# Rework of the two-part residual join: square sums split over Pool, Vector and Tensor engines, with weight preparation and statistics matmuls rescheduled

A Trainium2 kernel in raw Bass, reviewed for correctness before it was run.

## The reference

~~~python
import math
import jax, jax.numpy as jnp
from jax import lax
import numpy as np
D_MODEL = 1024
BATCH = 1
SEQ = 256
DEPTH = 2
N_MIXERS = 2
N_META = 16
RMS_EPS = 1e-6
RET_HEADS = 4
RET_QK_DIM = D_MODEL // RET_HEADS
RET_V_DIM = 2 * D_MODEL // RET_HEADS
RET_CHUNK = 128
ROPE_BASE = 10000.0
LRU_WIDTH = D_MODEL
LRU_BLOCKS = 4
LRU_BLOCK_W = LRU_WIDTH // LRU_BLOCKS
LRU_C = 8.0
LRU_CONV_W = 4
LRU_CONV_LEFT = 2
FFN_HIDDEN = 3 * D_MODEL
FFN_CONV_W = 3
FFN_CONV_LEFT = 1
N_RET = (DEPTH + 1) // 2
N_LRU = DEPTH // 2
kernel_name = "hybrid_retention_rglru_convffn_encoder"
def rmsnorm(x, g):
    xf = x.astype(jnp.float32)
    y = xf * lax.rsqrt(jnp.mean(xf * xf, axis=-1, keepdims=True) + RMS_EPS)
    return (y * g.astype(jnp.float32)).astype(x.dtype)
def dwconv(x, w, b, left):
    K, C = w.shape
    y = lax.conv_general_dilated(
        x, w.astype(x.dtype)[:, None, :], window_strides=(1,),
        padding=[(left, K - 1 - left)], dimension_numbers=("NWC", "WIO", "NWC"),
        feature_group_count=C)
    return y + b.astype(x.dtype)
def rotary(x, pos):
    d = x.shape[-1]
    inv = ROPE_BASE ** (-jnp.arange(0, d, 2, dtype=jnp.float32) / d)
    ang = pos[:, None] * inv[None, :]
    cos = jnp.cos(ang)[None, :, None, :]
    sin = jnp.sin(ang)[None, :, None, :]
    x1, x2 = x[..., : d // 2], x[..., d // 2:]
    return jnp.concatenate([x1 * cos - x2 * sin, x2 * cos + x1 * sin], axis=-1)
def retention_one_direction(q, k, v, log_gamma, include_diag):
    B, H, Tp, dk = q.shape
    dv = v.shape[-1]
    C = RET_CHUNK
    N = Tp // C
    idx = jnp.arange(C, dtype=jnp.float32)
    diff = idx[:, None] - idx[None, :]
    mask = diff >= 0 if include_diag else diff > 0
    lg = log_gamma[:, None, None]
    intra_decay = jnp.where(mask[None], jnp.exp(lg * jnp.maximum(diff, 0.0)[None]), 0.0)
    q_decay = jnp.exp(log_gamma[:, None] * (idx + 1.0)[None])[..., None]
    k_decay = jnp.exp(log_gamma[:, None] * (C - 1.0 - idx)[None])[..., None]
    chunk_decay = jnp.exp(log_gamma * C)[:, None, None]
    def to_chunks(t):
        return t.reshape(B, H, N, C, t.shape[-1]).transpose(2, 0, 1, 3, 4)
    def body(R, inp):
        qc, kc, vc = inp
        s = jnp.einsum("bhid,bhjd->bhij", qc, kc) * intra_decay
        o = jnp.einsum("bhij,bhje->bhie", s, vc) + jnp.einsum("bhid,bhde->bhie", qc, R) * q_decay
        R = chunk_decay * R + jnp.einsum("bhjd,bhje->bhde", kc * k_decay, vc)
        return R, o
    R0 = jnp.zeros((B, H, dk, dv), jnp.float32)
    _, o = lax.scan(body, R0, (to_chunks(q), to_chunks(k), to_chunks(v)))
    return o.transpose(1, 2, 0, 3, 4).reshape(B, H, Tp, dv)
def retention_mixer(h, w_in, w_out, pos):
    B, T, _ = h.shape
    proj = h @ w_in
    q, k, v, g = jnp.split(proj, [D_MODEL, 2 * D_MODEL, 4 * D_MODEL], axis=-1)
    q = rotary(q.astype(jnp.float32).reshape(B, T, RET_HEADS, RET_QK_DIM), pos)
    k = rotary(k.astype(jnp.float32).reshape(B, T, RET_HEADS, RET_QK_DIM), pos) * (RET_QK_DIM ** -0.5)
    v = v.astype(jnp.float32).reshape(B, T, RET_HEADS, RET_V_DIM)
    pad = (-T) % RET_CHUNK
    def prep(t):
        return jnp.pad(t.transpose(0, 2, 1, 3), ((0, 0), (0, 0), (pad, 0), (0, 0)))
    q, k, v = prep(q), prep(k), prep(v)
    log_gamma = jnp.log1p(-jnp.exp2(-5.0 - jnp.arange(RET_HEADS, dtype=jnp.float32)))
    fwd = retention_one_direction(q, k, v, log_gamma, True)
    flip = lambda t: jnp.flip(t, axis=2)
    bwd = flip(retention_one_direction(flip(q), flip(k), flip(v), log_gamma, False))
    o = (fwd + bwd)[:, :, pad:].transpose(0, 2, 1, 3)
    mu = jnp.mean(o, axis=-1, keepdims=True)
    var = jnp.var(o, axis=-1, keepdims=True)
    o = ((o - mu) * lax.rsqrt(var + RMS_EPS)).reshape(B, T, RET_HEADS * RET_V_DIM)
    y = jax.nn.silu(g.astype(jnp.float32)) * o
    return y.astype(h.dtype) @ w_out
def rglru_one_direction(x, w_a, b_a, w_i, b_i, lam, reverse):
    B, T, R = x.shape
    xb = x.reshape(B, T, LRU_BLOCKS, LRU_BLOCK_W)
    ga = jnp.einsum("btnd,nde->btne", xb, w_a.astype(jnp.float32)).reshape(B, T, R) + b_a.astype(jnp.float32)
    gi = jnp.einsum("btnd,nde->btne", xb, w_i.astype(jnp.float32)).reshape(B, T, R) + b_i.astype(jnp.float32)
    r = jax.nn.sigmoid(ga)
    i = jax.nn.sigmoid(gi)
    log_a = -LRU_C * r * jax.nn.softplus(-lam.astype(jnp.float32))
    a = jnp.exp(log_a)
    u = jnp.sqrt(-jnp.expm1(2.0 * log_a)) * (i * x)
    def combine(e1, e2):
        a1, b1 = e1
        a2, b2 = e2
        return a1 * a2, a2 * b1 + b2
    _, hs = lax.associative_scan(combine, (a, u), reverse=reverse, axis=1)
    return hs
def rglru_mixer(h, w_in, conv_w, conv_b, w_a, b_a, w_i, b_i, lam, w_out):
    proj = h @ w_in
    gate, xr = jnp.split(proj, 2, axis=-1)
    xr = dwconv(xr, conv_w, conv_b, LRU_CONV_LEFT).astype(jnp.float32)
    y = (rglru_one_direction(xr, w_a[0], b_a[0], w_i[0], b_i[0], lam[0], False)
         + rglru_one_direction(xr, w_a[1], b_a[1], w_i[1], b_i[1], lam[1], True))
    y = y * jax.nn.gelu(gate.astype(jnp.float32), approximate=True)
    return y.astype(h.dtype) @ w_out
def conv_ffn(h, w_in, conv_w, conv_b, w_out):
    u = dwconv(h @ w_in, conv_w, conv_b, FFN_CONV_LEFT)
    val, gate = jnp.split(u, 2, axis=-1)
    return (jax.nn.gelu(gate, approximate=True) * val) @ w_out
def setup_inputs(seed: int = 0) -> dict:
    key = jax.random.key(seed)
    ks = jax.random.split(key, 20)
    D, R, F, NB, bw = D_MODEL, LRU_WIDTH, FFN_HIDDEN, LRU_BLOCKS, LRU_BLOCK_W
    nrm = jax.random.normal
    a0 = jax.random.uniform(ks[12], (N_LRU, 2, R), jnp.float32, 0.9, 0.999)
    p = a0 ** (1.0 / LRU_C)
    lam = jnp.log(p) - jnp.log1p(-p)
    return {
        "x": nrm(ks[0], (BATCH, SEQ, D), jnp.float32),
        "meta_tokens": nrm(ks[1], (N_META, D), jnp.float32),
        "norm_gains": 1.0 + 0.05 * nrm(ks[2], (DEPTH, 4, D), jnp.float32),
        "ret_w_in": nrm(ks[3], (N_RET, D, 6 * D), jnp.float32) * D ** -0.5,
        "ret_w_out": nrm(ks[4], (N_RET, 2 * D, D), jnp.float32) * (2 * D) ** -0.5,
        "lru_w_in": nrm(ks[5], (N_LRU, D, 2 * R), jnp.float32) * D ** -0.5,
        "lru_conv_w": nrm(ks[6], (N_LRU, LRU_CONV_W, R), jnp.float32) * LRU_CONV_W ** -0.5,
        "lru_conv_b": 0.01 * nrm(ks[7], (N_LRU, R), jnp.float32),
        "lru_w_a": nrm(ks[8], (N_LRU, 2, NB, bw, bw), jnp.float32) * bw ** -0.5,
        "lru_b_a": 0.01 * nrm(ks[9], (N_LRU, 2, R), jnp.float32),
        "lru_w_i": nrm(ks[10], (N_LRU, 2, NB, bw, bw), jnp.float32) * bw ** -0.5,
        "lru_b_i": 0.01 * nrm(ks[11], (N_LRU, 2, R), jnp.float32),
        "lru_lambda": lam,
        "lru_w_out": nrm(ks[13], (N_LRU, R, D), jnp.float32) * R ** -0.5,
        "ffn_w_in": nrm(ks[14], (DEPTH, D, 2 * F), jnp.float32) * D ** -0.5,
        "ffn_conv_w": nrm(ks[15], (DEPTH, FFN_CONV_W, 2 * F), jnp.float32) * FFN_CONV_W ** -0.5,
        "ffn_conv_b": 0.01 * nrm(ks[16], (DEPTH, 2 * F), jnp.float32),
        "ffn_w_out": nrm(ks[17], (DEPTH, F, D), jnp.float32) * F ** -0.5,
    }
def reference(x, meta_tokens, norm_gains, ret_w_in, ret_w_out, lru_w_in, lru_conv_w,
              lru_conv_b, lru_w_a, lru_b_a, lru_w_i, lru_b_i, lru_lambda, lru_w_out,
              ffn_w_in, ffn_conv_w, ffn_conv_b, ffn_w_out):
    B = x.shape[0]
    meta = jnp.broadcast_to(meta_tokens.astype(x.dtype)[None], (B, N_META, D_MODEL))
    h = jnp.concatenate([meta, x], axis=1)
    pos = jnp.arange(h.shape[1], dtype=jnp.float32)
    for i in range(DEPTH):
        g = norm_gains[i]
        j = i // N_MIXERS
        a = rmsnorm(h, g[0])
        if i % N_MIXERS == 0:
            m = retention_mixer(a, ret_w_in[j], ret_w_out[j], pos)
        else:
            m = rglru_mixer(a, lru_w_in[j], lru_conv_w[j], lru_conv_b[j], lru_w_a[j],
                            lru_b_a[j], lru_w_i[j], lru_b_i[j], lru_lambda[j], lru_w_out[j])
        h = h + rmsnorm(m, g[1])
        f = conv_ffn(rmsnorm(h, g[2]), ffn_w_in[i], ffn_conv_w[i], ffn_conv_b[i], ffn_w_out[i])
        h = h + rmsnorm(f, g[3])
    return h[:, N_META:]
_drawn_inputs = setup_inputs
def setup_inputs(seed=0):
    import zlib
    import numpy as np
    out = dict(_drawn_inputs(seed))
    spreads = {}
    factors = {'lru_b_a': 45.412, 'lru_b_i': 27.139, 'ffn_conv_b': 3.056}
    for name, (base, spread) in spreads.items():
        noise = np.random.default_rng([zlib.crc32(name.encode()), seed]).standard_normal(out[name].shape)
        drawn = base * np.exp(spread * noise) if base else spread * noise
        out[name] = __import__('jax').numpy.asarray(drawn.astype(out[name].dtype))
    for name, factor in factors.items():
        out[name] = (out[name] * factor).astype(out[name].dtype)
    return out
~~~

## The kernel before

This version passed the check below.

Parts that the change does not touch are left out, as marked.

~~~python
from contextlib import ExitStack
import concourse.bass as bass
from concourse import mybir
import numpy as np
F32 = mybir.dt.float32
F16 = mybir.dt.float16
ALU = mybir.AluOpType
ACTF = mybir.ActivationFunctionType
AX_X = mybir.AxisListType.X
P = 128
BANK = 512
EPS = 1e-6
W_SCALE = 2.0 ** 6
A_SCALE = 2.0 ** 4
UNSCALE = 1.0 / (W_SCALE * A_SCALE)
D = 1024
SEQ = 256
META = 16
T = SEQ + META
DT = D // P
HEADS = 4
FFN = 3 * D
FT = FFN // P
LRU_TAPS, LRU_LEFT = 4, 2
LRU_BLOCKS = 4
TOK_TILES = [(0, P), (P, P), (2 * P, T - 2 * P)]
NTT = len(TOK_TILES)
HEAD_V = 2 * D // HEADS
DECAY_W = 2 * P + T
KC = 8
CW = 512
SUB = 4
RET_IN = [3 * h for h in range(HEADS)]
RET_OUT = 3 * HEADS
FFN_CHUNKS = 2 * FFN // CW
FFN_OUT_K = FFN // (KC * P)
# ... lines 37 to 43 left out
CHUNKS = FFN1_OUT + 2 * FFN_OUT_K
PE_ORDER = (list(range(FFN0_OUT)) + FFN0_OUT_AT + [XR0, XR1, GT0, GT1, LRU_OUT, LRU_OUT + 1]
            + list(range(FFN1_IN, CHUNKS)))
RANK = {c: n for n, c in enumerate(PE_ORDER)}
RING = [c for c in PE_ORDER if c not in (FFN0_IN + 1, XR0, XR1, GT0, LRU_OUT + 1, FFN1_IN + 1)]
RING_RANK = {c: n for n, c in enumerate(RING)}
def ffn_out(layer, n):
    return FFN1_OUT + n if layer else FFN0_OUT_AT[n]
def used(c, q=SUB - 1):
# ... lines 53 to 55 left out
JOIN_ORDER = (2, 3, 0, 1, 4, 5, 6, 7)
SPLIT = T - 96
NORM_BASE = (0, DT, 3 * DT, 5 * DT)
PARTS = (slice(0, SPLIT), slice(SPLIT, T))
STAGGERED = (RET_OUT + 3, ffn_out(0, 2 * FFN_OUT_K - 1))
def freed(c, q):
    return used(before(c), SUB - 1 if before(c) in STAGGERED else q)
RET_OUT_ORDER = [(0, 0), (0, 1), (1, 0), (1, 1)]
_order = ([("pre", 0)] + [("head", h) for h in range(HEADS)] + [("post", 0, 0), ("post", 0, 1), ("pre", 1)]
          + [("post", 1, 0), ("post", 1, 1), ("pre", 2), ("post", 2), ("pre", 3)])
ESTIMATE = {which: n + 1 for n, which in enumerate(_order)}
MEAN = {which: n + 1 for n, which in enumerate(w for w in _order if w[0] != "head")}
Y_FFN = [HEADS, HEADS + FFN_CHUNKS + 4]
Y_LRU = HEADS + FFN_CHUNKS
LRU_PARS = 88
TOKEN_LOADS = [(0, 1), (1, 1), (2, 2), (4, 2), (6, 2)]
TOKEN_LOAD_OF = [n for n, (_, count) in enumerate(TOKEN_LOADS) for _ in range(count)]
# ... lines 73 to 76 left out
def build(nc, tokens, gain_cols, gains, lru_pars, ffn_pars, ret_w_in, ret_w_out, lru_w_in, lru_w_a, lru_w_i, lru_w_out,
          ffn_w_in, ffn_w_out, ident, rope, decay, out):
    ctx = ExitStack()
    with ctx:
        def sb(name, shape, dt=F32):
            return ctx.enter_context(nc.sbuf_tensor(name, shape, dt))
        def sem(name):
            return ctx.enter_context(nc.semaphore(name))
# ... lines 85 to 141 left out
        R_HI, R_LO = 32, 64
# ... lines 143 to 181 left out
        ps = ctx.enter_context(nc.psum_tensor("ps", [P, 8, BANK], F32))
        X, Y = 0, 4
        GATE_SET = [X, Y, X, Y, Y, X, Y, X]
        STAT = X
        STAT_IN = [Y + 3, X + 3, Y + 3, Y + 3]
        FULL = [X, Y]
        PART_BANK = [(Y, X), (X, Y)]
        FFN_BANKS = [(Y, X), (X, Y)]
# ... lines 190 to 193 left out
        LAST = X + 2
        GN = X + 3
        def gain(norm, dt):
            return gains_sb[:, norm * DT + dt:norm * DT + dt + 1]
        LC, LB, LBA, LBI, LL = 0, 32, 40, 56, 72
# ... lines 199 to 217 left out
        par_raw = sem("par_raw")
        par_ready = sem("par_ready")
        lam_abs = sem("lam_abs")
        lam_exp = sem("lam_exp")
        eps_set = sem("eps_set")
        warm_set = sem("warm_set")
        ident_landed = sem("ident_landed")
        m_sq = sem("m_sq")
        m_scaled = sem("m_scaled")
        m_sq_b = sem("m_sq_b")
        m_part = sem("m_part")
        part_up = sem("part_up")
        h_new = sem("h_new")
        h_sq = sem("h_sq")
        sum_h = sem("sum_h")
        sum_m = sem("sum_m")
        ms_up = sem("ms_up")
        rs_est = sem("rs_est")
        rs_made = sem("rs_made")
        ahi_made = sem("ahi_made")
        alo_made = sem("alo_made")
        rope_scaled = sem("rope_scaled")
        rot_done = sem("rot_done")
        qkhi_made = sem("qkhi_made")
        qklo_made = sem("qklo_made")
# ... lines 243 to 312 left out
        def _(sp):
# ... lines 314 to 346 left out
            def load_tokens(n):
                dt, count = TOKEN_LOADS[n]
                sp.dma_start(hT[:, dt:dt + count, :], tokens[:, dt:dt + count, :]).then_inc(x_landed[n], 16)
            for k0, count, signal in ((0, 1, first_landed[0]), (1, 1, first_landed[1]), (2, 2, w_landed[0][0]),
                                      (4, 2, first_landed[2]), (6, 2, w_landed[0][1])):
# ... lines 352 to 366 left out
            for n, (half, kg) in enumerate(RET_OUT_ORDER):
                load_plain(RET_OUT + n, wo, kg * KC, half * CW)
            def load_ffn(layer, first_in):
                with sp.Fori(0, FFN_CHUNKS // 2) as i:
                    for b in range(2):
# ... lines 372 to 392 left out
            load_ffn(1, FFN1_IN)
            sp.wait_ge(h_new, 3 * DT)
            sp.dma_start(g_row, gains[1, 3, :].partition_broadcast(P)).then_inc(g_row_landed, 16)
            sp.wait_ge(blocks_made, 2)
# ... lines 397 to 409 left out
        def _(act):
            def prep(c, q, i=0):
# ... lines 412 to 417 left out
                elif c == GT0:
                    act.wait_ge(w_used, used(ffn_out(0, 2 * FFN_OUT_K - 2)))
                elif c == XR1:
                    act.wait_ge(w_used, used(FFN0_IN + 1))
                elif c == FFN1_IN + 1:
                    act.wait_ge(w_used, used(XR1))
                elif c == LRU_OUT + 1:
                    act.wait_ge(gates_up, 8)
# ... lines 426 to 439 left out
            def norm_input(i, t0, weights_after=()):
                for n, dt in enumerate(JOIN_ORDER):
                    act.wait_ge(h_new, (i - 1) * DT + n + 1)
                    high(i, dt, t0)
                    act.activation(sq[:, dt, t0:T], hT[:, dt, t0:T], ACTF.Square).then_inc(h_sq, 1)
                    if n in weights_after:
                        prep(FFN1_IN + 1, weights_after.index(n))
            def norm_tokens():
                for dt in range(DT):
# ... lines 449 to 456 left out
                    if dt % 2:
                        act.activation(sq[:, dt - 1:dt + 1, :], hT[:, dt - 1:dt + 1, :],
                                       ACTF.Square).then_inc(h_sq, 2)
            def estimate_part(i, part):
                n = ESTIMATE[("post", i, part)]
# ... lines 462 to 467 left out
            def out_square(c, i, half, n, t0, q=SUB - 1):
# ... lines 469 to 473 left out
                act.activation(sq[:, half * 4 + n, t0:T], ps[:, bank + n, t0:T], ACTF.Square,
                               scale=UNSCALE).then_inc(m_sq, 1)
            def out_squares(c, i, half, t0, q=SUB - 1):
                for n in range(4):
                    out_square(c, i, half, n, t0, q)
            def part_square(c, i, part, n):
# ... lines 480 to 483 left out
                act.activation(sq[:, 4 + n, PARTS[part]], part_out(i, part, n), ACTF.Square,
                               scale=UNSCALE).then_inc(m_sq_b if part else m_sq, 1)
            def part_scale(i, part, n):
                act.activation(mT[:, 4 + n, PARTS[part]], part_out(i, part, n), ACTF.Copy,
                               scale=gain(2 * i + 1, 4 + n)).then_inc(m_part, 1)
            def part_high(i, part, pair):
                act.wait_ge(h_new, i * DT + 4 * part + pair + 1)
                for dt in (2 * pair, 2 * pair + 1):
                    last = act.activation(a_hi[:, dt, PARTS[part]], hT[:, dt, PARTS[part]], ACTF.Copy,
                                          scale=gain(2 * i + 2, dt))
                last.then_inc(ahi_made, 2)
            def part_h_square(part, pair):
                two = slice(2 * pair, 2 * pair + 2)
                act.activation(sq[:, two, PARTS[part]], hT[:, two, PARTS[part]], ACTF.Square).then_inc(h_sq, 1)
            def join_parts(c, i, weights_between=None):
                load_estimate_table()
                for n in range(4):
                    if weights_between is not None:
                        prep(weights_between, n)
                    part_square(c, i, 0, n)
                    part_scale(i, 0, n)
                estimate_part(i, 0)
                for n in range(2):
                    part_square(c, i, 1, n)
                    part_scale(i, 1, n)
                part_high(i, 0, 0)
                part_square(c, i, 1, 2)
                part_square(c, i, 1, 3)
                part_high(i, 0, 1)
                part_scale(i, 1, 2)
                part_scale(i, 1, 3)
# ... lines 515 to 524 left out
            for n in range(2):
                act.dma_start(hT[:, n, :], tokens[:, n, :]).then_inc(x_landed[n], 16)
                if n == 0:
                    act.dma_start(gains_sb[:], gain_cols).then_inc(gain_landed, 16)
# ... lines 529 to 598 left out
                    prep(c + 4, q)
                if h == 0:
                    act.wait_ge(par_raw, 1)
                    act.activation(lam[:, 0, :], par[:, LL:LL + 16], ACTF.Abs).then_inc(lam_abs, 1)
                    act.wait_ge(lam_abs, 1)
                    act.activation(lam[:, 1, :], lam[:, 0, :], ACTF.Exp, scale=-1.0).then_inc(lam_exp, 1)
            c = RET_OUT
            estimate(Y, 0, gn_up, HEADS, ESTIMATE[("head", HEADS - 1)])
            head_y(HEADS - 1)
            for q in range(SUB):
                prep(c + 2, q)
            out_squares(c + 1, 0, 0, 0)
            for n in (3, 4, 5):
                for q in range(SUB):
                    prep(c + n, q)
            join_parts(c + 3, 0)
            prep(FFN0_IN + 2, 0)
            prep(FFN0_IN + 2, 1)
            estimate_input(1, 0)
            def ffn_chunk(layer, first_in, j):
                t0 = ffn_first(layer)
                b, c = j % 2, first_in + j
                n0 = layer * FFN_CHUNKS + j
                act.wait_ge(u_out, n0 + 1)
                if n0 >= 2:
                    act.wait_ge(fy_raw, n0 - 1)
                for n in range(4):
                    last = act.activation(u_cv[b][:, n, t0:T], u_in[b][:, n, t0:T], ACTF.Identity,
# ... lines 627 to 641 left out
                act.activation(y_hi[:, 2 * j:2 * j + 2, t0:T], u_y[b][:, :, t0:T], ACTF.Copy).then_inc(yhi_made, 1)
                prep(c + 3, 1)
            def ffn_in(layer, first_in):
                for j in range(FFN_CHUNKS):
                    ffn_chunk(layer, first_in, j)
            ffn_in(0, FFN0_IN)
            for c in range(FFN0_OUT + 2, GT1 + 1):
                if c == ffn_out(0, 2 * FFN_OUT_K - 2):
                    out_squares(ffn_out(0, FFN_OUT_K - 1), 1, 0, 0)
                for q in range(SUB):
                    if (c, q) not in ((FFN0_OUT + 2, 0), (FFN0_OUT + 2, 1)):
                        prep(c, q)
            join_parts(ffn_out(0, 2 * FFN_OUT_K - 1), 1, GT0)
            prep(LRU_OUT, 0)
            prep(LRU_OUT, 1)
            estimate_input(2, 0)
            def x_middle(k, tiles):
                act.wait_ge(x_out, k + 1)
                for n in tiles:
                    j = 4 * k + n
                    act.activation(xc[:, j, :], x_raw[k][:, n, :], ACTF.Identity, scale=lpar(LC, LRU_LEFT * DT + j),
                                   bias=lpar(LB, j)).then_inc(x_mid, 1)
            def x_high(k, pair):
                act.wait_ge(x_conv, 2 * k + pair + 1)
                act.activation(xc_hi[k][:, 2 * pair:2 * pair + 2, :], xc[:, 4 * k + 2 * pair:4 * k + 2 * pair + 2, :],
                               ACTF.Copy).then_inc(xhi_made, 1)
            def gates(n):
# ... lines 669 to 772 left out
            for n in range(2 * FFN_OUT_K):
# ... lines 774 to 780 left out
                if n == FFN_OUT_K:
                    for tt in range(2):
                        act.wait_ge(w_used, used(FFN1_OUT + FFN_OUT_K - 1))
                        fin_square(X + tt, slice(0, BANK), fin_s[:, 0, tt:tt + 1], tt)
            act.wait_ge(w_used, used(CHUNKS - 1, 0))
# ... lines 786 to 793 left out
        def _(dve):
            step = [0]
            def mark(ins):
                step[0] += 1
                ins.then_inc(dve_step, 1)
                return step[0]
            def after(n):
                dve.wait_ge(dve_step, n)
            def link(ins):
                after(mark(ins))
            def prep(c, q, i=0):
# ... lines 805 to 826 left out
            def out_scale(i, t0):
                for dt in range(4 if i < 2 else 2):
                    dve.wait_ge(m_sq, i * DT + dt + 1)
                    last = dve.tensor_scalar(mT[:, dt, t0:T], ps[:, (FULL + [X])[i] + dt, t0:T], gain(2 * i + 1, dt), None,
                                             ALU.mult)
                last.then_inc(m_scaled, 1)
            def rsqrt_part(i, part):
                cols = PARTS[part]
                dve.wait_ge(rs_est, ESTIMATE[("post", i, part)])
# ... lines 836 to 838 left out
                dve.scalar_tensor_tensor(out=rs[:, cols], in0=rs1[:, cols], scalar=3.0, in1=rs0[:, cols],
                                         op0=ALU.subtract, op1=ALU.mult).then_inc(rs_made, 1)
                dve.wait_ge(rs_made, ESTIMATE[("post", i, part)])
            def part_low(i, part, pair):
                dve.wait_ge(ahi_made, (i + 1) * DT + DT * (i + part) + 2 * pair + 2)
                for dt in (2 * pair, 2 * pair + 1):
                    last = dve.scalar_tensor_tensor(out=a_lo[:, dt, PARTS[part]], in0=hT[:, dt, PARTS[part]],
                                                    scalar=gain(2 * i + 2, dt), in1=a_hi[:, dt, PARTS[part]],
                                                    op0=ALU.mult, op1=ALU.subtract)
                last.then_inc(alo_made, 2)
            def residual_part(i, part):
                cols = PARTS[part]
                rsqrt_part(i, part)
                dve.wait_ge(m_scaled, i + 1)
                for pair in range(5):
                    if pair < 4:
                        two = slice(2 * pair, 2 * pair + 2)
                        if pair >= 2:
                            dve.wait_ge(m_part, 8 * i + 4 * part + 2 * pair - 2)
                        link(dve.tensor_tensor(mT[:, two, cols], mT[:, two, cols],
                                               rs[:, cols].unsqueeze(1).to_broadcast([P, 2, cols.stop - cols.start]),
                                               ALU.mult))
                        dve.tensor_tensor(hT[:, two, cols], hT[:, two, cols], mT[:, two, cols],
                                          ALU.add).then_inc(h_new, 1)
                    if pair:
                        part_low(i, part, pair - 1)
            def residual_parts(i):
                residual_part(i, 0)
                residual_part(i, 1)
                dve.wait_ge(h_sq, (i + 2) * DT)
                two, four = sq[:, 0:2, :], sq[:, 4:6, :]
                mark(dve.tensor_tensor(two, two, sq[:, 2:4, :], ALU.add))
                link(dve.tensor_tensor(four, four, sq[:, 6:8, :], ALU.add))
                link(dve.tensor_tensor(two, two, four, ALU.add))
                dve.tensor_tensor(sq_sum[:], sq[:, 0, :], sq[:, 1, :], ALU.add).then_inc(sum_h, 1)
            def residual(i, t0):
                rsqrt(rs, STAT, t0, ESTIMATE[("post", i)])
                dve.wait_ge(m_scaled, i + 1)
                for n in range(DT + 1):
                    if n < DT:
                        dt = JOIN_ORDER[n]
                        to = mT[:, dt, t0:T]
                        if dt < 2:
                            link(dve.tensor_tensor(to, to, rs[:, t0:T], ALU.mult))
                        else:
                            link(dve.scalar_tensor_tensor(out=to, in0=ps[:, (X, Y)[dt // 4] + dt % 4, t0:T],
                                                          scalar=gain(2 * i + 1, dt), in1=rs[:, t0:T],
                                                          op0=ALU.mult, op1=ALU.mult))
                        dve.tensor_tensor(hT[:, dt, t0:T], hT[:, dt, t0:T], to, ALU.add).then_inc(h_new, 1)
                    if n:
                        norm_low(i + 1, n - 1, JOIN_ORDER[n - 1], t0)
                two, four, six = sq[:, 0:2, t0:T], sq[:, 2:4, t0:T], sq[:, 4:6, t0:T]
                dve.wait_ge(h_sq, (i + 1) * DT + 4)
                mark(dve.tensor_tensor(two, two, four, ALU.add))
                if i == 2:
                    prep(FFN1_IN + 1, 0)
                    prep(FFN1_IN + 1, 1)
                dve.wait_ge(h_sq, (i + 2) * DT)
                link(dve.tensor_tensor(six, six, sq[:, 6:8, t0:T], ALU.add))
                link(dve.tensor_tensor(two, two, six, ALU.add))
                dve.tensor_tensor(sq_sum[:, t0:T], sq[:, 0, t0:T], sq[:, 1, t0:T], ALU.add).then_inc(sum_h, 1)
            dve.memset(y_lo[:, 0, :], 0.0).then_inc(warm_set, 1)
            dve.memset(eps_sb[:], EPS).then_inc(eps_set, 1)
# ... lines 902 to 915 left out
            for n in range(2):
                dve.wait_ge(h_sq, 4 * n + 4)
                dve.tensor_tensor(sq[:, 4 * n:4 * n + 2, :], sq[:, 4 * n:4 * n + 2, :], sq[:, 4 * n + 2:4 * n + 4, :],
                                  ALU.add).then_inc(sq_pair, 1)
            dve.wait_ge(sq_pair, 2)
            dve.tensor_tensor(sq[:, 0:2, :], sq[:, 0:2, :], sq[:, 4:6, :], ALU.add).then_inc(sum_h, 1)
            for c, q in ((1, 0), (1, 1)):
                prep(c, q)
# ... lines 924 to 956 left out
            def lru_rates():
# ... lines 958 to 970 left out
                dve.tensor_scalar(spc[:, 0, :], z2, 2.0, None, ALU.mult)
                dve.tensor_scalar(spc[:, 1, :], z2, -4.0, None, ALU.mult).then_inc(par_ready, 1)
            cos = rope_sb[:, 0:1, :].to_broadcast([P, 2, T])
            sin = rope_sb[:, 1:2, :].to_broadcast([P, 2, T])
# ... lines 975 to 1044 left out
                    prep(c + 4, q)
                if h == 0:
                    lru_rates()
            c = RET_OUT
            rsqrt(rs, Y, 0, ESTIMATE[("head", HEADS - 1)])
            head_y(HEADS - 1)
            head_low(HEADS - 1)
            for q in range(SUB):
                prep(c + 2, q)
            out_scale(0, 0)
            for n in (3, 4, 5):
                for q in range(SUB):
                    prep(c + n, q)
            residual_parts(0)
            prep(FFN0_IN + 2, 0)
            prep(FFN0_IN + 2, 1)
            rsqrt_input(1, 0)
            def ffn_chunk(layer, first_in, j):
                t0 = ffn_first(layer)
                b, c = j % 2, first_in + j
                s = FFN_BANKS[layer][b]
                n0 = layer * FFN_CHUNKS + j
                dve.wait_ge(w_used, used(c))
                times_rs(u_in[b], s, t0).then_inc(u_out, 1)
                if (layer, j) != (0, 0):
# ... lines 1070 to 1082 left out
                dve.wait_ge(gelu_done, n0 + 1)
                dve.tensor_tensor(u_y[b][:, :, t0:T], u_y[b][:, :, t0:T], u_cv[b][:, 0:2, t0:T],
                                  ALU.mult).then_inc(fy_raw, 1)
                prep(c + 2, 3)
                dve.wait_ge(yhi_made, Y_FFN[layer] + j + 1)
                dve.tensor_tensor(y_lo[:, 2 * j:2 * j + 2, t0:T], u_y[b][:, :, t0:T], y_hi[:, 2 * j:2 * j + 2, t0:T],
                                  ALU.subtract).then_inc(fylo_made, 1)
            def ffn_in(layer, first_in):
                dve.wait_ge(par_raw, 1)
                for j in range(FFN_CHUNKS):
                    ffn_chunk(layer, first_in, j)
            ffn_in(0, FFN0_IN)
            for c in range(FFN0_OUT + 2, GT0 + 1):
                if c == ffn_out(0, 2 * FFN_OUT_K - 2):
                    out_scale(1, 0)
                for q in range(SUB):
                    prep(c, q)
            residual_parts(1)
            prep(LRU_OUT, 0)
            rsqrt_input(2, 0)
            def x_evict(k):
                dve.wait_ge(w_used, used((XR0, XR1)[k]))
                times_rs(x_raw[k], (X, Y)[k]).then_inc(x_out, 1)
            def x_tap(k, pair, tap):
                shift = tap - LRU_LEFT
                a, b = max(0, -shift), T - max(0, shift)
                for n in (2 * pair, 2 * pair + 1):
                    j = 4 * k + n
                    dve.wait_ge(x_mid, j + 1)
                    last = dve.scalar_tensor_tensor(
                        out=xc[:, j, a:b], in0=x_raw[k][:, n, a + shift:b + shift], scalar=lpar(LC, tap * DT + j),
                        in1=xc[:, j, a:b], op0=ALU.mult, op1=ALU.add)
                return last
            def x_taps(k, pair, taps):
                for tap in taps:
                    if tap == LRU_TAPS - 1:
                        x_tap(k, pair, tap).then_inc(x_conv, 1)
                    else:
                        tapped = mark(x_tap(k, pair, tap))
                        after(tapped)
            def x_low(k, pair):
                dve.wait_ge(xhi_made, 2 * k + pair + 1)
                dve.tensor_tensor(xc_lo[k][:, 2 * pair:2 * pair + 2, :], xc[:, 4 * k + 2 * pair:4 * k + 2 * pair + 2, :],
                                  xc_hi[k][:, 2 * pair:2 * pair + 2, :], ALU.subtract).then_inc(xlo_made, 1)
            def gated_x(blk):
                x_both = xc[:, 2 * blk:2 * blk + 2, :].unsqueeze(1).to_broadcast([P, 2, 2, T])
# ... lines 1129 to 1142 left out
            def lru_drive(blk, v):
                dve.wait_ge(root, blk + 1)
                after(v)
                return mark(dve.tensor_tensor(li[blk], li[blk], lr[blk], ALU.mult))
            def lru_scan(blk, driven, a=None):
                after(driven)
                if a is None:
# ... lines 1150 to 1163 left out
            def gate_evict(k):
                dve.wait_ge(w_used, used((GT0, GT1)[k]))
                times_rs(ggel[k], (X, Y)[k], T0_LRU_OUT).then_inc(gt_out, 1)
            def lru_y(blk, both):
# ... lines 1168 to 1173 left out
            def lru_y_low(blk):
                two = slice(2 * blk, 2 * blk + 2)
                dve.wait_ge(yhi_made, Y_LRU + blk + 1)
                dve.tensor_tensor(y_lo[:, two, T0_LRU_OUT:T], xc[:, two, T0_LRU_OUT:T],
                                  y_hi[:, two, T0_LRU_OUT:T], ALU.subtract).then_inc(ylo_made, 1)
            x_evict(0)
            prep(LRU_OUT, 1)
# ... lines 1181 to 1227 left out
            prep(LRU_OUT + 2, 1)
            dve.wait_ge(m_sq, 2 * DT + 4)
            dve.tensor_tensor(sq[:, 0:2, T0_LRU_OUT:T], sq[:, 0:2, T0_LRU_OUT:T], sq[:, 2:4, T0_LRU_OUT:T],
                              ALU.add).then_inc(sum_m, 1)
            out_scale(2, T0_LRU_OUT)
            prep(LRU_OUT + 2, 2)
# ... lines 1234 to 1257 left out
            def transposed(half):
                four = slice(4 * half, 4 * half + 4)
                dve.transpose(h_blocks[:, four, :], hT[:, four, META:T]).then_inc(blocks_made, 1)
            for n in range(2 * FFN_OUT_K):
                c = FFN1_OUT + n
# ... lines 1263 to 1284 left out
        def _(pool):
            step = [0]
            def link(ins):
                step[0] += 1
                ins.then_inc(pool_step, 1)
                pool.wait_ge(pool_step, step[0])
            def sum_parts(i):
                pool.wait_ge(m_sq, i * DT + 2)
                ins = pool.tensor_tensor(sq_sum[:], sq[:, 0, :], sq[:, 1, :], ALU.add)
                for dt in (2, 3):
                    link(ins)
                    pool.wait_ge(m_sq, i * DT + dt + 1)
                    ins = pool.tensor_tensor(sq_sum[:], sq_sum[:], sq[:, dt, :], ALU.add)
                for part, cols in enumerate(PARTS):
                    for n in range(3):
                        if (part, n) != (1, 0):
                            link(ins)
                        if part:
                            pool.wait_ge(m_sq_b, 4 * i + n + 1)
                        else:
                            pool.wait_ge(m_sq, i * DT + 4 + n + 1)
                        ins = pool.tensor_tensor(sq_sum[:, cols], sq_sum[:, cols], sq[:, 4 + n, cols], ALU.add)
                    ins.then_inc(sum_m, 1)
            for n, size in enumerate((D, HEAD_V)):
                pool.memset(ones_sb[:, n, :], 1.0 / size).then_inc(ones_set, 1)
            pool.memset(v_hi[:, 2, :], 0.0).then_inc(zeroed, 1)
            pool.memset(s_hi[:, 2, :], 0.0).then_inc(zeroed, 1)
            for h in range(HEADS):
                pool.wait_ge(o_sq, h + 1)
                link(pool.tensor_tensor(osq[:, 0:2, :], osq[:, 0:2, :], osq[:, 2:4, :], ALU.add))
                pool.tensor_tensor(osq[:, 0, :], osq[:, 0, :], osq[:, 1, :], ALU.add).then_inc(sum_o, 1)
            pool.wait_ge(ms_up, MEAN[("pre", 0)])
            sum_parts(0)
            pool.wait_ge(ms_up, MEAN[("pre", 1)])
            sum_parts(1)
        @block.tensor
        def _(pe):
            def three(o, w_h, w_l, x_h, x_l, start, stop):
                pe.matmul(o, w_h, x_h, start=start, stop=False)
                pe.matmul(o, w_h, x_l, start=False, stop=False)
                return pe.matmul(o, w_l, x_h, start=False, stop=stop)
            def chunk(c, banks, xh, xl, k0, t0, first=True, last=True, need=None, i=0, stat=None, stat_k=KC - 1,
                      bank3=None):
                wh, wl = weights(c)
                for k in range(KC):
# ... lines 1330 to 1342 left out
                    if k % 2 == 1:
                        mm.then_inc(w_used, 1)
            def chunk_bank3_last(c, banks, xh, xl, t0, stat, stat_k, bank3):
                wh, wl = weights(c)
                def tile(n, k):
# ... lines 1348 to 1393 left out
            def chunk_normed(c, i, t0):
                wh, wl = weights(c)
                for at, k in enumerate(JOIN_ORDER):
# ... lines 1397 to 1399 left out
                    for n in range(4):
                        if (at, n) == (0, 3):
                            pe.wait_ge(h_new, (i - 1) * DT + 2)
                        col = slice(n * P, (n + 1) * P)
                        pe.matmul(ps[:, X + n, t0:T], wh[:, k, col], a_hi[:, k, t0:T], start=at == 0, stop=False)
# ... lines 1405 to 1413 left out
            def normed_parts(c, i, k_mean):
                wh, wl = weights(c)
                bank = PART_BANK[i - 1][0]
                for part, cols in enumerate(PARTS):
                    for k in range(KC):
# ... lines 1419 to 1428 left out
                        for n in range(4):
                            mm = pe.matmul(ps[:, bank + n, cols], wh[:, k, n * P:(n + 1) * P], a_lo[:, k, cols],
                                           start=False, stop=k == KC - 1)
                        if part and k % 2 == 1:
                            mm.then_inc(w_used, 1)
            def part_sum(i, part):
                pe.wait_ge(sum_m, 2 * i + part + 1)
                o = part_mean(i, part, PARTS[part])
                pe.matmul(o, ones_sb[:, 0, :], sq_sum[:, PARTS[part]], start=True, stop=False)
                if part:
                    pe.wait_ge(m_sq_b, 4 * i + 4)
                else:
                    pe.wait_ge(m_sq, i * DT + DT)
                pe.matmul(o, ones_sb[:, 0, :], sq[:, DT - 1, PARTS[part]], start=False, stop=True).then_inc(ms_up, 1)
            def part_product(i, part, n, c, k, k0, first, last):
                wh, wl = weights(c)
                col, cols = slice(n * P, (n + 1) * P), PARTS[part]
                return three(part_out(i, part, n), wh[:, k, col], wl[:, k, col], y_hi[:, k0 + k, cols],
                             y_lo[:, k0 + k, cols], first, last)
            def chunk_parts(c, i, k0, first):
                for part in range(2):
                    if part and first:
                        pe.wait_ge(m_scaled, i + 1)
                    for k in range(KC):
                        if part == 0 and k % 2 == 0:
# ... lines 1454 to 1458 left out
            def last_parts(c, i, k0):
                pe.wait_ge(wlo_made, SUB * (c + 1))
                for part in range(2):
                    for n in range(4):
# ... lines 1463 to 1466 left out
                        mm.then_inc(w_used if part else part_up, 1)
            def mean_input(i, t0):
                def issue():
                    pe.wait_ge(sum_h, i + 1)
# ... lines 1471 to 1478 left out
                return issue
            def stat_in_read(i):
                return lambda: pe.wait_ge(rs_made, ESTIMATE[("pre", i)])
            def mean_part(i, t0, dt, start=False):
                if start:
                    pe.wait_ge(m_scaled, i + 1)
                if dt is None:
                    pe.wait_ge(sum_m, i + 1)
                else:
                    pe.wait_ge(m_sq, i * DT + dt + 1)
                mm = pe.matmul(ps[:, STAT, t0:T], ones_sb[:, 0, :],
                               sq_sum[:, t0:T] if dt is None else sq[:, dt, t0:T], start=start, stop=dt == DT - 1)
# ... lines 1491 to 1547 left out
            pe.wait_ge(g_out, HEADS)
            chunk(c, X, y_hi, y_lo, 0, 0, last=False, need=heads, stat=lambda: head_norm(HEADS - 1, Y),
                  stat_k=6)
            chunk(c + 1, X, y_hi, y_lo, KC, 0, first=False, need=heads)
            chunk_parts(c + 2, 0, 0, True)
            last_parts(c + 3, 0, KC)
            def ffn_in(layer, first_in, i_sub):
                t0 = ffn_first(layer)
                if layer == 0:
                    normed_parts(first_in, i_sub, 2)
                else:
                    chunk_normed(first_in, i_sub, t0)
                chunk_bank3_last(first_in + 1, FFN_BANKS[layer][1], a_hi, a_lo, t0, mean_input(i_sub, t0), 4,
                                 stat_in_read(i_sub))
                with pe.Fori(0, FFN_CHUNKS // 2 - 1) as i:
                    for b in range(2):
                        pe.wait_ge(u_out, layer * FFN_CHUNKS + b + 1 + 2 * i)
                        chunk(first_in + 2 + b, FFN_BANKS[layer][b], a_hi, a_lo, 0, t0, i=i)
            def gated(layer):
                return lambda k: pe.wait_ge(fylo_made, layer * FFN_CHUNKS + k // 2 + 1)
            ffn_in(0, FFN0_IN, 1)
            for n in range(2 * FFN_OUT_K - 1):
                half, kg = divmod(n, FFN_OUT_K)
                if kg == 0:
                    pe.wait_ge(u_out, FFN_CHUNKS - 1 + half)
# ... lines 1573 to 1577 left out
            def lru_gates(k, free):
                wh, wl = [v[k].rearrange("p (q g k e) -> p q g k e", q=4, g=2, k=2) for v in (gw_hi, gw_lo)]
                for q in range(4):
# ... lines 1581 to 1583 left out
                    pe.wait_ge(signal, n)
                    if q % 2 == 0:
                        pe.wait_ge(xlo_made, 2 * k + q // 2 + 1)
                    for g in range(2):
                        for m in range(2):
                            for kk in range(2):
                                col = slice(m * P, (m + 1) * P)
                                mm = three(ps[:, s + 2 * g + m, 0:T], wh[:, q, g, kk, col],
                                           wl[:, q, g, kk, col], xc_hi[k][:, b2 + kk, :],
                                           xc_lo[k][:, b2 + kk, :], kk == 0, kk == 1)
                    mm.then_inc(gates_up, 1)
            normed_parts(XR0, 2, 2)
            chunk_bank3_last(XR1, Y, a_hi, a_lo, 0, mean_input(2, 0), 4, stat_in_read(2))
            lru_gates(0, [(x_out, 1), (x_out, 2), (r_out, 1), (r_out, 2)])
            pe.wait_ge(r_out, 3)
            chunk(GT0, X, a_hi, a_lo, 0, T0_LRU_OUT)
            lru_gates(1, [(r_out, 4), (gt_out, 1), (r_out, 5), (r_out, 6)])
            pe.wait_ge(r_out, 7)
            chunk(GT1, Y, a_hi, a_lo, 0, T0_LRU_OUT)
            pe.wait_ge(r_out, 8)
            for blk in range(LRU_BLOCKS):
                c = LRU_OUT + blk // 2
                wh, wl = weights(c)
                pe.wait_ge(yhi_made, Y_LRU + blk + 1)
                for half in range(2):
# ... lines 1609 to 1632 left out
                    mm.then_inc(w_used, 1)
            pe.wait_ge(sum_m, 5)
            for dt in (0, 1, 4, 5, 6, 7):
                mean_part(2, T0_LRU_OUT, dt, start=dt == 0)
# ... lines 1637 to 1671 left out
_PLAIN = ["ret_w_in", "ret_w_out", "lru_w_in", "lru_w_a", "lru_w_i", "lru_w_out", "ffn_w_in", "ffn_w_out"]
# ... lines 1673 to 1692 left out
def kernel(**inputs):
# ... lines 1694 to 1700 left out
    for name, a in named.items():
        arrays[f"in_{name}"] = a
        args.append(nc.dram_tensor(f"in_{name}", a.shape, mybir.dt.from_np(a.dtype), kind="ExternalInput").ap())
    args.append(nc.dram_tensor("out", (1, SEQ, D), F32, kind="ExternalOutput").ap())
# ... lines 1705 to 1708 left out
~~~

## The change

The change shortens the path from the last output projection to the next normalisation. For the first token part, Pool now sums only tiles 0 to 3. The Vector engine folds tiles 4 to 6 of the first token part into `sq[:, 4]`, and the mean matmul adds that partial as a third product. Weight preparation moves into the gaps of `join_parts`, the last `part_low` of each part moves behind the next independent work, and the input mean is issued at k = 2 instead of 4.

~~~diff
--- before.py
+++ after.py
@@ -226,8 +226,9 @@
         m_scaled = sem("m_scaled")
         m_sq_b = sem("m_sq_b")
         m_part = sem("m_part")
         part_up = sem("part_up")
+        part_added = sem("part_added")
         h_new = sem("h_new")
         h_sq = sem("h_sq")
         sum_h = sem("sum_h")
         sum_m = sem("sum_m")
@@ -494,13 +495,13 @@
                 last.then_inc(ahi_made, 2)
             def part_h_square(part, pair):
                 two = slice(2 * pair, 2 * pair + 2)
                 act.activation(sq[:, two, PARTS[part]], hT[:, two, PARTS[part]], ACTF.Square).then_inc(h_sq, 1)
-            def join_parts(c, i, weights_between=None):
+            def join_parts(c, i, weights_between):
                 load_estimate_table()
                 for n in range(4):
-                    if weights_between is not None:
-                        prep(weights_between, n)
+                    if n in weights_between:
+                        prep(*weights_between[n])
                     part_square(c, i, 0, n)
                     part_scale(i, 0, n)
                 estimate_part(i, 0)
                 for n in range(2):
@@ -607,12 +608,12 @@
             head_y(HEADS - 1)
             for q in range(SUB):
                 prep(c + 2, q)
             out_squares(c + 1, 0, 0, 0)
-            for n in (3, 4, 5):
+            for n in (3, 4):
                 for q in range(SUB):
                     prep(c + n, q)
-            join_parts(c + 3, 0)
+            join_parts(c + 3, 0, {n: (FFN0_IN + 1, n) for n in range(SUB)})
             prep(FFN0_IN + 2, 0)
             prep(FFN0_IN + 2, 1)
             estimate_input(1, 0)
             def ffn_chunk(layer, first_in, j):
@@ -650,9 +651,11 @@
                     out_squares(ffn_out(0, FFN_OUT_K - 1), 1, 0, 0)
                 for q in range(SUB):
                     if (c, q) not in ((FFN0_OUT + 2, 0), (FFN0_OUT + 2, 1)):
                         prep(c, q)
-            join_parts(ffn_out(0, 2 * FFN_OUT_K - 1), 1, GT0)
+            join_parts(ffn_out(0, 2 * FFN_OUT_K - 1), 1, {2: (GT0, 0), 3: (GT0, 1)})
+            prep(GT0, 2)
+            prep(GT0, 3)
             prep(LRU_OUT, 0)
             prep(LRU_OUT, 1)
             estimate_input(2, 0)
             def x_middle(k, tiles):
@@ -847,28 +850,37 @@
                                                     op0=ALU.mult, op1=ALU.subtract)
                 last.then_inc(alo_made, 2)
             def residual_part(i, part):
                 cols = PARTS[part]
-                rsqrt_part(i, part)
                 dve.wait_ge(m_scaled, i + 1)
-                for pair in range(5):
-                    if pair < 4:
-                        two = slice(2 * pair, 2 * pair + 2)
-                        if pair >= 2:
-                            dve.wait_ge(m_part, 8 * i + 4 * part + 2 * pair - 2)
-                        link(dve.tensor_tensor(mT[:, two, cols], mT[:, two, cols],
-                                               rs[:, cols].unsqueeze(1).to_broadcast([P, 2, cols.stop - cols.start]),
-                                               ALU.mult))
-                        dve.tensor_tensor(hT[:, two, cols], hT[:, two, cols], mT[:, two, cols],
-                                          ALU.add).then_inc(h_new, 1)
+                for pair in range(4):
+                    two = slice(2 * pair, 2 * pair + 2)
+                    if pair >= 2:
+                        dve.wait_ge(m_part, 8 * i + 4 * part + 2 * pair - 2)
+                    link(dve.tensor_tensor(mT[:, two, cols], mT[:, two, cols],
+                                           rs[:, cols].unsqueeze(1).to_broadcast([P, 2, cols.stop - cols.start]),
+                                           ALU.mult))
+                    dve.tensor_tensor(hT[:, two, cols], hT[:, two, cols], mT[:, two, cols],
+                                      ALU.add).then_inc(h_new, 1)
                     if pair:
                         part_low(i, part, pair - 1)
+            def part_add(i, n):
+                cols = PARTS[0]
+                dve.wait_ge(m_sq, i * DT + 5 + n)
+                if n == 2:
+                    dve.wait_ge(part_added, 2 * i + 1)
+                dve.tensor_tensor(sq[:, 4, cols], sq[:, 4, cols], sq[:, 4 + n, cols], ALU.add).then_inc(part_added, 1)
             def residual_parts(i):
+                rsqrt_part(i, 0)
                 residual_part(i, 0)
+                rsqrt_part(i, 1)
+                part_low(i, 0, 3)
                 residual_part(i, 1)
+                two, four = sq[:, 0:2, :], sq[:, 4:6, :]
+                dve.wait_ge(h_sq, (i + 1) * DT + 6)
+                mark(dve.tensor_tensor(two, two, sq[:, 2:4, :], ALU.add))
+                part_low(i, 1, 3)
                 dve.wait_ge(h_sq, (i + 2) * DT)
-                two, four = sq[:, 0:2, :], sq[:, 4:6, :]
-                mark(dve.tensor_tensor(two, two, sq[:, 2:4, :], ALU.add))
                 link(dve.tensor_tensor(four, four, sq[:, 6:8, :], ALU.add))
                 link(dve.tensor_tensor(two, two, four, ALU.add))
                 dve.tensor_tensor(sq_sum[:], sq[:, 0, :], sq[:, 1, :], ALU.add).then_inc(sum_h, 1)
             def residual(i, t0):
@@ -1053,8 +1065,11 @@
                 prep(c + 2, q)
             out_scale(0, 0)
             for n in (3, 4, 5):
                 for q in range(SUB):
+                    if (n, q) == (5, 3):
+                        part_add(0, 1)
+                        part_add(0, 2)
                     prep(c + n, q)
             residual_parts(0)
             prep(FFN0_IN + 2, 0)
             prep(FFN0_IN + 2, 1)
@@ -1091,14 +1106,20 @@
                 dve.wait_ge(par_raw, 1)
                 for j in range(FFN_CHUNKS):
                     ffn_chunk(layer, first_in, j)
             ffn_in(0, FFN0_IN)
-            for c in range(FFN0_OUT + 2, GT0 + 1):
+            for c in range(FFN0_OUT + 2, GT0):
                 if c == ffn_out(0, 2 * FFN_OUT_K - 2):
                     out_scale(1, 0)
                 for q in range(SUB):
                     prep(c, q)
+            part_add(1, 1)
+            prep(GT0, 0)
+            part_add(1, 2)
+            prep(GT0, 1)
             residual_parts(1)
+            prep(GT0, 2)
+            prep(GT0, 3)
             prep(LRU_OUT, 0)
             rsqrt_input(2, 0)
             def x_evict(k):
                 dve.wait_ge(w_used, used((XR0, XR1)[k]))
@@ -1294,18 +1315,17 @@
                 for dt in (2, 3):
                     link(ins)
                     pool.wait_ge(m_sq, i * DT + dt + 1)
                     ins = pool.tensor_tensor(sq_sum[:], sq_sum[:], sq[:, dt, :], ALU.add)
-                for part, cols in enumerate(PARTS):
-                    for n in range(3):
-                        if (part, n) != (1, 0):
-                            link(ins)
-                        if part:
-                            pool.wait_ge(m_sq_b, 4 * i + n + 1)
-                        else:
-                            pool.wait_ge(m_sq, i * DT + 4 + n + 1)
-                        ins = pool.tensor_tensor(sq_sum[:, cols], sq_sum[:, cols], sq[:, 4 + n, cols], ALU.add)
-                    ins.then_inc(sum_m, 1)
+                ins.then_inc(sum_m, 1)
+                pool.wait_ge(sum_m, 2 * i + 1)
+                cols = PARTS[1]
+                for n in range(3):
+                    if n:
+                        link(ins)
+                    pool.wait_ge(m_sq_b, 4 * i + n + 1)
+                    ins = pool.tensor_tensor(sq_sum[:, cols], sq_sum[:, cols], sq[:, 4 + n, cols], ALU.add)
+                ins.then_inc(sum_m, 1)
             for n, size in enumerate((D, HEAD_V)):
                 pool.memset(ones_sb[:, n, :], 1.0 / size).then_inc(ones_set, 1)
             pool.memset(v_hi[:, 2, :], 0.0).then_inc(zeroed, 1)
             pool.memset(s_hi[:, 2, :], 0.0).then_inc(zeroed, 1)
@@ -1437,8 +1457,10 @@
                 pe.matmul(o, ones_sb[:, 0, :], sq_sum[:, PARTS[part]], start=True, stop=False)
                 if part:
                     pe.wait_ge(m_sq_b, 4 * i + 4)
                 else:
+                    pe.wait_ge(part_added, 2 * i + 2)
+                    pe.matmul(o, ones_sb[:, 0, :], sq[:, 4, PARTS[0]], start=False, stop=False)
                     pe.wait_ge(m_sq, i * DT + DT)
                 pe.matmul(o, ones_sb[:, 0, :], sq[:, DT - 1, PARTS[part]], start=False, stop=True).then_inc(ms_up, 1)
             def part_product(i, part, n, c, k, k0, first, last):
                 wh, wl = weights(c)
@@ -1556,9 +1578,9 @@
                 if layer == 0:
                     normed_parts(first_in, i_sub, 2)
                 else:
                     chunk_normed(first_in, i_sub, t0)
-                chunk_bank3_last(first_in + 1, FFN_BANKS[layer][1], a_hi, a_lo, t0, mean_input(i_sub, t0), 4,
+                chunk_bank3_last(first_in + 1, FFN_BANKS[layer][1], a_hi, a_lo, t0, mean_input(i_sub, t0), (2, 4)[layer],
                                  stat_in_read(i_sub))
                 with pe.Fori(0, FFN_CHUNKS // 2 - 1) as i:
                     for b in range(2):
                         pe.wait_ge(u_out, layer * FFN_CHUNKS + b + 1 + 2 * i)
@@ -1592,9 +1614,9 @@
                                            wl[:, q, g, kk, col], xc_hi[k][:, b2 + kk, :],
                                            xc_lo[k][:, b2 + kk, :], kk == 0, kk == 1)
                     mm.then_inc(gates_up, 1)
             normed_parts(XR0, 2, 2)
-            chunk_bank3_last(XR1, Y, a_hi, a_lo, 0, mean_input(2, 0), 4, stat_in_read(2))
+            chunk_bank3_last(XR1, Y, a_hi, a_lo, 0, mean_input(2, 0), 2, stat_in_read(2))
             lru_gates(0, [(x_out, 1), (x_out, 2), (r_out, 1), (r_out, 2)])
             pe.wait_ge(r_out, 3)
             chunk(GT0, X, a_hi, a_lo, 0, T0_LRU_OUT)
             lru_gates(1, [(r_out, 4), (gt_out, 1), (r_out, 5), (r_out, 6)])
~~~

## The check

The check is the build for the chip, then a run in the instruction-level simulator with its race detector on. The run must end, and the outputs must be finite and agree with the reference within bounds. The ways it can end:

A. it passes
B. a data race: two accesses to the same memory (SBUF, PSUM or DRAM) that nothing orders, a PSUM bank conflict among them
C. a semaphore race: a wait that different increments can meet, or an increment or clear that is not ordered with a wait and can change what the wait sees
D. deadlock or hang: instructions wait on each other for ever, whether the build finds the cycle, the simulator stops, or the run times out
E. NaN or inf turns up in an output or on the way
F. wrong values: finite, but they differ from the reference by more than the check allows
G. a read of memory that was never written or still holds another tile's data, or an access out of bounds
H. the build refuses the kernel: no space, an operand or instruction that the hardware rules do not allow, or a check of the builder such as low-precision accumulation
I. the chip stops the program with an error

## The review, before the run

**Mean bank of part 0 (least trusted).** `part_sum(i, 0)` waits on `sum_m` and then writes `o` with `start=True`.
- Before, the first `sum_m` of each `i` came after Pool had waited for `m_sq` of `i * DT + 4 + n + 1` with n = 2, which is 8i+7. ACT runs `part_square` then `part_scale` per n. So 8i+7 proved that `part_out(i, 0, 0)` and `part_out(i, 0, 1)` had been squared and scaled.
- Now `ins.then_inc(sum_m, 1)` follows tile 3, so `sum_m >= 2i+1` proves only `m_sq >= 8i+4`. Those are the half-0 squares, before any part-0 square.
- The new wait `pe.wait_ge(part_added, 2 * i + 2)` would prove `m_sq >= 8i+7`, but it stands after the `start=True` matmul.

The definition of `part_mean` is not shown, so its bank must be inferred.
- It takes `part` as well as `cols`, so `part` presumably chooses the bank, as `PART_BANK[i][part]`.
- For part 1, `normed_parts` appears to issue the sum at k = 2 while the `PART_BANK[i][0]` banks hold open groups. That mean then has to overwrite an evacuated tile 0 or 1 of `PART_BANK[i][1]`.
- By symmetry, part 0's mean overwrites tile 0 or 1 of `PART_BANK[i][0]`, the tile ACT is about to square and scale.

No other visible wait helps. `m_scaled` needs only `m_sq` 8i+4, and `wlo_made` covers weights. The PE write is therefore unordered with ACT's reads of the same bank and columns. The Trainium skill's PSUM page says TensorE and another engine on one bank and quadrant collide.

**Part 1 sum.** `sum_m >= 2i+2` still needs `m_sq_b >= 4i+3`, so scales 0 and 1 are finished. Safe.

**`sq` tiles.**
- `part_add(i, 1)` waits for 8i+6 and `part_add(i, 2)` for 8i+7 plus `part_added >= 2i+1`. Both match their inputs.
- Pool touches only part 1 of tiles 4 to 6, so columns are disjoint.
- ACT's later overwrite of `sq` follows `ms_up`, which follows every reader.

**`sq_sum`.** Pool writes part-1 columns while PE reads part 0; these are disjoint. Pool waits on its own first increment before reading its result. The total stays two increments per `i`, so the later wait for 5 still holds.

**Early `two` add.** `h_sq >= (i + 1) * DT + 6` is enough if six squares cover tiles 0 to 3 of both parts. That holds for the order part 0 pairs 0–3, then part 1 pairs 0–1. The ACT lines are hidden, so this is a smaller doubt. The later `link` waits cover the earlier `mark`.

**`part_low` of pair 3.** It now follows `rsqrt_part(i, 1)`, which needs the part-1 mean. PE issues that at k = 2, before it needs k = 6. No cycle. The `alo_made` order is unchanged.

**Weight preparation.**
- For `i` = 0, ACT runs `FFN0_IN + 1` q = n before square n. DVE does q 0 to 2, waits for squares up to n = 2, then does q 3.
- For `i` = 1, ACT puts GT0 q 0 and 1 at n = 2 and 3, with q 2 and 3 after the join. DVE uses the same order.
- The per-quarter counters remain in chunk order, and PE needs GT0 only after XR1 and the first gates. No cycle found.

**Statistics at k = 2.** `mean_input` waits for `sum_h`, which DVE makes before anything that depends on the rest of that chunk. The bank-3 tile still waits for `rs_made`. No cycle, and no new bank hazard.

**Numerics and shapes.** Tiles 0–3, 4–6 and 7 are each counted once. Only fp32 summation order changes.

Chances: A 0.27, B 0.62, C 0.02, D 0.04, E 0.01, F 0.02, G 0.01, H 0.01, I 0.00.

Forecast: B

## The result

The version failed with a data race.

~~~text
PsumBankConflict: PSUM bank conflict (core 0): PE WRITE(ps) and the earlier Activation READ(ps) both use PSUM bank 4, partitions 0-31, and nothing orders them: the earlier instruction is Activation instruction #188 and engine PE is only synchronized with Activation instructions through #180. Two engines may not access one 2048-byte PSUM bank within the same 32-partition quadrant at the same time, reads included and whether or not their bytes overlap (here partitions 0-127 on Activation and 0-127 on PE): the bank is one single-ported RAM per partition and the hardware does not arbitrate. On trn2 the NEFF runs to completion and NRT reports TRAINIUM_NC_ERROR_TYPE_PSUM_COLLISION (NRT_EXEC_COMPLETED_WITH_ERR, code 1004), a colliding read can return corrupted data and a colliding Activation or DVE write is mostly dropped; measured for every pairing of a PE write, an Activation read or write and a DVE read or write in one block, clean across quadrants and across banks. Order the two with a semaphore wait, or put them on different banks. (neuron-cc's scheduler fences such pairs, in a pass concourse does not run; Tile serializes the accesses to each PSUM bank.)
Prior Instruction I-796 : ACT Activation out=[dt.float32@mT_set+1088:[[2176, 128], [1, 176]]] in=[dt.float32@ps_set+2048:[[4096, 128], [1, 176]], 0, dt.float32@gains_sb_set+12:[[64, 128], [1, 1]], 0] func=ActivationFunctionType.Copy  update:S[m_part]++1
Current Instruction I-5877 :  PE Matmult wait:S[sum_m]>=1 out=[dt.float32@ps_set+2304:[[4096, 128], [1, 176]]] in=[dt.float32@sq_sum_set:[[272, 128], [1, 176]], dt.float32@ones_sb_set:[[256, 128], [1, 128]]] start_tensor_calc=True stop_tensor_calc=False tile_size=(128, 128) tile_position=(0, 0) 
~~~

## The repair

A later version passed the same check. Against the failing version:

~~~diff
--- before.py
+++ after.py
@@ -1447,24 +1447,25 @@
                             pe.matmul(ps[:, bank + n, cols], wl[:, k, col], a_hi[:, k, cols], start=False, stop=False)
                         pe.wait_ge(alo_made, NORM_BASE[i] + DT * part + 2 * (k // 2) + 2)
                         for n in range(4):
                             mm = pe.matmul(ps[:, bank + n, cols], wh[:, k, n * P:(n + 1) * P], a_lo[:, k, cols],
                                            start=False, stop=k == KC - 1)
                         if part and k % 2 == 1:
                             mm.then_inc(w_used, 1)
             def part_sum(i, part):
                 pe.wait_ge(sum_m, 2 * i + part + 1)
+                if part == 0:
+                    pe.wait_ge(part_added, 2 * i + 2)
                 o = part_mean(i, part, PARTS[part])
                 pe.matmul(o, ones_sb[:, 0, :], sq_sum[:, PARTS[part]], start=True, stop=False)
                 if part:
                     pe.wait_ge(m_sq_b, 4 * i + 4)
                 else:
-                    pe.wait_ge(part_added, 2 * i + 2)
                     pe.matmul(o, ones_sb[:, 0, :], sq[:, 4, PARTS[0]], start=False, stop=False)
                     pe.wait_ge(m_sq, i * DT + DT)
                 pe.matmul(o, ones_sb[:, 0, :], sq[:, DT - 1, PARTS[part]], start=False, stop=True).then_inc(ms_up, 1)
             def part_product(i, part, n, c, k, k0, first, last):
                 wh, wl = weights(c)
                 col, cols = slice(n * P, (n + 1) * P), PARTS[part]
                 return three(part_out(i, part, n), wh[:, k, col], wl[:, k, col], y_hi[:, k0 + k, cols],
                              y_lo[:, k0 + k, cols], first, last)
             def chunk_parts(c, i, k0, first):
~~~

## Which parts matter

Each of these was run through the same check:

- only the part of the repair at lines 1456 to 1456 (from `o = part_mean(i, part, PARTS[part])`) of the failing version: passed the check
- only the part of the repair at lines 1461 to 1461 (from `pe.wait_ge(part_added, 2 * i + 2)`) of the failing version: failed with a data race, as before

## Why

**The fault.** `part_sum(i, part)` begins with `pe.wait_ge(sum_m, 2 * i + part + 1)` and then issues the mean matmul with `start=True`. The change altered what the first `sum_m` of each `i` proves, and the wait that could replace the lost proof was placed one matmul too late.

**Before the change.** Pool raised the part-0 `sum_m` only after its loop had passed `pool.wait_ge(m_sq, i * DT + 4 + n + 1)` for n = 0, 1, 2. The last value is 8i+7. In `join_parts`, the Activation engine runs `part_square(c, i, 0, n)` and then `part_scale(i, 0, n)` for each n. The square that raises `m_sq` to 8i+7 therefore comes after the scales of n = 0 and n = 1 in Activation order. The wait was there for data in `sq`, and it also told PE that those PSUM reads were over.

**After the change.** Pool runs `ins.then_inc(sum_m, 1)` right after tile 3. That proves only `m_sq` at 8i+4, the half-0 squares. `part_add` took over tiles 5 and 6, and its second increment needs 8i+7. PE's `pe.wait_ge(part_added, 2 * i + 2)` stood after the `start=True` matmul.

**The message by numbers.**
- The PE matmul waits for `S[sum_m]>=1`, which is i = 0, part = 0. It reads `sq_sum` and has `start_tensor_calc=True`, so it is the first matmul of `part_sum(0, 0)`.
- Its output `ps_set+2304` is 4·512 + 256: bank 4, columns 256 to 431.
- The Activation read at `ps_set+2048` is bank 4, columns 0 to 175. It writes `mT_set+1088`, which is 4·272 and hence tile 4. Its scale is at `gains_sb_set+12`, which is `gain(1, 4)`. It is `part_scale(0, 0, 0)`.

The columns are disjoint but the bank is the same, and nothing orders the two. PE was synchronised with Activation only through #180, while the scale is #188. So the fault is a bank conflict, not an overwrite of the tile.

**The repair.** The lines that count are those inserted before `o = part_mean(i, part, PARTS[part])`: for part 0, PE now waits for `part_added` at 2i+2 before its first write. Vector issues that increment after `m_sq` reaches 8i+7, and Activation reaches 8i+7 after the scale of n = 0. The insertion alone passed. This is a cure: it restores the order the old Pool loop gave, now through Vector.

Deleting the old wait is tidying, since it becomes redundant. The deletion alone failed with a data race, as expected, because it adds no order.

**Not settled.** The message names one conflict, at i = 0; i = 1 is not shown, although the same lines run for it. The lines that define `part_mean` and call `part_sum` are left out, so the bank is known only from the message. A direct wait on `m_sq` of 8i+6 before the first matmul would also place it after the scale of n = 0 in Activation order; not run.

## On a chip

It can do harm on a chip. The Trainium skill's PSUM page says a TensorE write meeting a ScalarE read in one bank and quadrant raises a collision even at disjoint columns, the run ends with status 1004, and the read can return wrong data. Whether the two overlap in time in this kernel was not measured.

## The review in hindsight

The review forecast B and named the pair that the tool reported. The deciding step was working out what the first `sum_m` proves: "`sum_m >= 2i+1` proves only `m_sq >= 8i+4`", together with the remark that the `part_added` wait "stands after the `start=True` matmul".

One detail was wrong. The review held that the part-1 mean "has to overwrite an evacuated tile 0 or 1", carried this over to part 0 by symmetry, and concluded that PE writes "the same bank and columns" as the Activation reads. The tool shows columns 256 to 431 against 0 to 175. The definition of `part_mean` is left out, so the place could only be inferred. Still, `BANK` is 512 and a part-0 tile is 176 columns wide, so its bank has 336 columns to spare, and an overwrite was not the only choice. The claim should have stopped at "same bank", which is enough for the fault.

## What to carry to other kernels

When an increment is moved earlier, list every consumer of its semaphore and what each learned from the old position, including buffers the producer never touches. Here a wait meant for sums in SBUF also kept PE out of a PSUM bank that Activation was still reading. A wait that restores the lost order must stand before the first instruction that writes the bank. Disjoint columns do not excuse the pair, because PSUM has to be guarded by bank and quadrant.
